# A change to a kernel

A Trainium2 kernel in raw Bass. Each change is traced through the code before it is run; then its result is given, and at the end why.

## The inputs

From the reference program:

~~~python
D_MODEL = 1024
BATCH = 1
SEQ = 256
DEPTH = 1
DEC_BATCH = 8
DEC_SEQ = 1
PAST_LEN = 1024
PAGE_SIZE = 128
H_A = 8
DH_A = 64
Q_BLOCK = 128
FORGET_BIAS = 7.0
H_B = 4
DK_B = 64
DV_B = 128
GLA_RANK = 16
GLA_TAU = 16.0
GLA_CHUNK = 64
N_EXPERTS = 32
TOP_K = 4
D_FF = 1024
SWIGLU_LIMIT = 7.0
SWIGLU_ALPHA = 1.702
MOE_BLOCK = 128
RMS_EPS = 1e-6
W_A = H_A * DH_A
WK_B = H_B * DK_B
WV_B = H_B * DV_B
IN_SIZES = (W_A, W_A, W_A, H_A, WK_B, WK_B, WV_B, WV_B, GLA_RANK, D_MODEL, D_MODEL)
D_IN = sum(IN_SIZES)
kernel_name = "fox_gla_parallel_moe_adaln_step"
_drawn_inputs = setup_inputs
def setup_inputs(seed: int = 0) -> dict:
    key = jax.random.key(seed)
    ks = jax.random.split(key, 40)
    n_pages = PAST_LEN // PAGE_SIZE
    n_phys = (DEC_BATCH * n_pages * 5) // 4
    f32 = jnp.float32
    def nrm(k, shape, scale):
        return jax.random.normal(k, shape, f32) * scale
    L = DEPTH
    d = D_MODEL
    inputs = {
        "x_prompt": nrm(ks[0], (BATCH, SEQ, d), 1.0),
        "x_sample": nrm(ks[1], (DEC_BATCH, DEC_SEQ, d), 1.0),
        "c_prompt": nrm(ks[2], (BATCH, d), 1.0),
        "c_sample": nrm(ks[3], (DEC_BATCH, d), 1.0),
        "cache_k": nrm(ks[4], (L, n_phys, PAGE_SIZE, H_A, DH_A), 1.0),
        "cache_v": nrm(ks[5], (L, n_phys, PAGE_SIZE, H_A, DH_A), 1.0),
        "cache_logf": jax.nn.log_sigmoid(FORGET_BIAS + nrm(ks[6], (L, n_phys, PAGE_SIZE, H_A), 1.0)),
        "state_gla": nrm(ks[7], (L, DEC_BATCH, H_B, DK_B, DV_B), 0.5),
        "page_table": jax.random.permutation(ks[8], n_phys)[:DEC_BATCH * n_pages]
                          .reshape(DEC_BATCH, n_pages).astype(jnp.int32),
        "g_mix": 1.0 + nrm(ks[9], (L, d), 0.01),
        "g_ffn": 1.0 + nrm(ks[10], (L, d), 0.01),
        "g_final": 1.0 + nrm(ks[11], (d,), 0.01),
        "w_ada": nrm(ks[12], (L, d, 6 * d), 0.5 * d ** -0.5),
        "b_ada": nrm(ks[13], (L, 6 * d), 0.01),
        "w_in": nrm(ks[14], (L, d, D_IN), d ** -0.5),
        "b_f": FORGET_BIAS + nrm(ks[15], (L, H_A), 0.5),
        "w_alpha": nrm(ks[16], (L, GLA_RANK, WK_B), GLA_RANK ** -0.5),
        "b_alpha": nrm(ks[17], (L, WK_B), 0.5),
        "g_gla": 1.0 + nrm(ks[18], (L, WV_B), 0.01),
        "w_branch": nrm(ks[19], (L, W_A + WV_B, d), W_A ** -0.5),
        "w_o": nrm(ks[20], (L, d, d), d ** -0.5),
        "w_router": nrm(ks[21], (L, d, N_EXPERTS), d ** -0.5),
        "b_router": nrm(ks[22], (L, N_EXPERTS), 0.01),
        "w_gu": nrm(ks[23], (L, N_EXPERTS, d, 2 * D_FF), d ** -0.5),
        "b_gu": nrm(ks[24], (L, N_EXPERTS, 2 * D_FF), 0.01),
        "w_d": nrm(ks[25], (L, N_EXPERTS, D_FF, d), D_FF ** -0.5),
        "b_d": nrm(ks[26], (L, N_EXPERTS, d), 0.01),
    }
    return inputs
def setup_inputs(seed=0):
    import zlib
    import numpy as np
    out = dict(_drawn_inputs(seed))
    spreads = {}
    factors = {'cache_k': 6.706,
     'cache_v': 5.467,
     'cache_logf': 200.0,
     'g_mix': 3.969,
     'g_ffn': 13.88,
     'g_final': 187.055,
     'g_gla': 30.05,
     'b_router': 24.821,
     'b_gu': 100.561,
     'b_d': 200.0}
    for name, (base, spread) in spreads.items():
        noise = np.random.default_rng([zlib.crc32(name.encode()), seed]).standard_normal(out[name].shape)
        drawn = base * np.exp(spread * noise) if base else spread * noise
        out[name] = __import__('jax').numpy.asarray(drawn.astype(out[name].dtype))
    for name, factor in factors.items():
        out[name] = (out[name] * factor).astype(out[name].dtype)
    return out
~~~

## The kernel

This version passes the check below. Parts that the changes do not touch are left out, as marked.

~~~python
from contextlib import ExitStack
import concourse.bass as bass
import numpy as np
from concourse import mybir
F32 = mybir.dt.float32
I32 = mybir.dt.int32
U32 = mybir.dt.uint32
ALU = mybir.AluOpType
ACT = mybir.ActivationFunctionType
AX_X = mybir.AxisListType.X
P = 128
D = 1024
KT = D // P
TP = 256
NS = 8
T = TP + NS
HA, DH = 8, 64
WA = HA * DH
HB, DK, DV = 4, 64, 128
CH = 64
NCH = TP // CH
PAGES, PAGE, N_PHYS = 8, 128, 80
NE, TOPK, FF = 32, 4, 1024
# ... lines 24 to 30 left out
EPS = 1e-6
# ... lines 32 to 39 left out
TOK_TILES = [(0, 128), (128, 128), (256, 8)]
# ... lines 41 to 45 left out
WIN = {"qa": (QA, 512), "ka": (KA, 512), "va": (VA, 512), "fqk": (QB, 512), "vb": (VB, 512),
# ... lines 47 to 49 left out
SLOT = 512 * KT
# ... lines 51 to 57 left out
VEC_ROWS = {"b_ada": (0, 48), "g_mix": (48, 8), "g_ffn": (56, 8), "g_final": (64, 8), "g_gla": (72, 4),
# ... lines 59 to 61 left out
def decoder_step(nc, x_prompt, x_sample, c_prompt, c_sample, cache_k, cache_v, cache_logf, state_gla,
# ... lines 63 to 66 left out
    with ExitStack() as ctx:
# ... lines 68 to 71 left out
        ps = ctx.enter_context(nc.psum_tensor("ps", [P, 8, 512], F32))
        ring = sb("ring", [P, SLOTS, SLOT])
        early = sb("early", [P, 2 * D + SLOT])
        zone = sb("zone", [P, 8656 + SLOT])
        spare_1024 = sb("spare_1024", [P, FF])
        ident = sb("ident", [P, P])
        ones = sb("ones", [P, P])
        before = sb("before", [P, P])
        after = sb("after", [P, P])
# ... lines 81 to 92 left out
        v_tok = sb("v_tok", [P, 2, WA])
        oT = sb("oT", [P, 4, T])
        attn = sb("attn", [P, 4, 384])
        gla_S = sb("gla_S", [P, NCH, 2, DV])
        f_tok = sb("f_tok", [P, 5, HA])
        dec_scores = sb("dec_scores", [P, HA * NS, PAGES])
        small = sb("small", [P, N_SMALL])
        rows_512 = sb("rows_512", [P, 512])
        def part(base, rows, off, *dims):
            n = int(np.prod(dims))
            ap = base[rows, off:off + n]
            if len(dims) == 2:
                return ap.rearrange("p (a b) -> p a b", b=dims[1])
            if len(dims) == 3:
                return ap.rearrange("p (a b c) -> p a b c", b=dims[1], c=dims[2])
            return ap
        def feature_columns(k):
            return slice((k // 2) * 2 * P + k % 2, (k // 2 + 1) * 2 * P, 2)
        ALLP = slice(0, P)
# ... lines 112 to 126 left out
        rbT = part(zone, ALLP, 5280, 4, T)
# ... lines 128 to 142 left out
        moving = part(zone, ALLP, 9424, HB, TP)
# ... lines 144 to 148 left out
        fT = part(attn_flat, slice(0, HA), 384, T)
        f_nabs = part(attn_flat, slice(0, HA), 648, T)
        alrT = part(attn_flat, slice(32, 48), 912, T)
        masked = rows_512[:, :]
        kd_tok = tok[:, 0, 0:512].rearrange("p (i c k) -> p i c k", i=2, c=NCH)
        stack = tok[:, 1:3, :].rearrange("p a b -> p (a b)").rearrange("p (c h v) -> p c h v", c=NCH, h=HB)
        c_rows = hT[0:9, :, :].rearrange("p a b -> p (a b)")[:, 0:D]
        junk = hT[:, :, :].rearrange("p a b -> p (a b)")[:, D + 64:2 * D + 64]
# ... lines 157 to 164 stand in the diff
        xg = part(zone, ALLP, 2112, KT, 4, CAP)
        gate_hid = part(zone, ALLP, 4160, 2 * FF)
        hid = part(zone, ALLP, 5184, FF)
        first_gate, first_sig = part(zone, ALLP, 4160, FF), spare_1024
        sig_ps = ps[:, 0:2, :].rearrange("p a b -> p (a b)")
        up_ps = ps[:, 2:4, :].rearrange("p a b -> p (a b)")
        b_gu_rows = part(zone, ALLP, 6208, 512)
        pick = part(zone, ALLP, 6720, 2, 4, PCAP)
        put = part(zone, ALLP, 7168, 3, 4, CAP)
        putT = part(zone, ALLP, 7936, 2, T)
        place = part(zone, ALLP, 8464, 3, NE)
        gates = part(zone, ALLP, 8560, 3, NE)
# ... lines 177 to 184 left out
        spare = {6: [[(gate_hid, 0, 2 * FF)], [(ye_tok[0], 0, FF), (ye_tok[1], FF, FF)]],
                 7: [[(zone, 0, 2 * FF)], [(oT_flat, 0, FF), (spare_1024, FF, FF)]]}
        def columns_in(homes, c):
            for home, c0, width in homes:
                if c0 <= c * 512 < c0 + width:
                    return home[:, c * 512 - c0:(c + 1) * 512 - c0]
        expert_row = dec_scores[:, :, :].rearrange("p a b -> p (a b)")[:, 0:4 * CAP].rearrange("p (e c) -> p e c", c=CAP)
        sample_acc = dec_scores[:, :, :].rearrange("p a b -> p (a b)")[:, 4 * CAP:4 * CAP + KT * NS].rearrange("p (k c) -> p k c", c=NS)
        at = [0]
        def tiny(rows, *dims):
            off = at[0]
            at[0] += int(np.prod(dims))
            assert at[0] <= N_SMALL, at[0]
# ... lines 198 to 203 stand in the diff
        qb_new = tiny(P, 2, NS, 2)
        s_new = tiny(P, HA, NS)
        f_diag = tiny(NS, HA, NS)
# ... lines 207 to 212 stand in the diff
        o_new = tiny(P, 4, NS)
        o_past = tiny(P, 4, NS)
        assert at[0] >= 512
        small_early = small[:, 0:512]
# ... lines 217 to 252 left out
        vector_full, vector_free = sem("vector_full"), sem("vector_free")
# ... lines 254 to 260 left out
        def sig(name):
            if name not in named:
                named[name] = sem("s_" + name)
            return named[name]
        v_index, a_index, q_index = {}, {}, {}
# ... lines 266 to 296 left out
        def load_pages(eng, item, half, done, slot_free):
            slot = landing[item][0]
            rows = (cache_k if item[0] == "K" else cache_v)[0].rearrange("n s h d -> n s (h d)")
# ... lines 300 to 303 left out
            for j, page in zip(order, pages):
                eng.dma_start(ring[:, slot, j * WA:(j + 1) * WA],
                              rows[bass.ds(page, 1), :, :].rearrange("a s c -> (a s) c")).then_inc(done, 16)
        block = ctx.enter_context(nc.Block())
        @block.tensor
        def _(pe):
            def vector_bank(ahead=0):
                n = len(v_index) + ahead
                if n >= 3:
                    pe.wait_ge(vector_free, n - 2)
                return ps[:, 2 + n % 3, :]
            def vector_filled(ins, name):
                ins.then_inc(vector_full, 1)
                v_index[name] = len(v_index) + 1
# ... lines 318 to 325 left out
            def from_vector(name):
                pe.wait_ge(vector_free, v_index[name])
            def from_scalar(name):
                pe.wait_ge(scalar_free, a_index[name])
# ... lines 330 to 334 left out
            def transpose(out, in_):
                n = in_.shape[0]
                return pe.transpose(out, in_, ident[0:n, 0:n])
            pe.wait_ge(sig("ones"), 1)
# ... lines 339 to 411 left out
            def project(item, col, width, name, last=False, free=True, halfway=None):
                w = slot_ap(item)[:, 0:WIN[item][1] * KT].rearrange("p (k c) -> p k c", k=KT)
                c0 = col - WIN[item][0]
# ... lines 415 to 470 left out
            for k in range(KT):
                pe.matmul(bank[0:HA, 0:T], w_f[:, k, :], hT[:, k, :], start=(k == 0), stop=(k == KT - 1),
                          skip_group_check=True)
                ins = pe.matmul(bank[32:48, 0:T], w_alr[:, k, :], hT[:, k, :], start=(k == 0), stop=(k == KT - 1),
                                skip_group_check=True)
# ... lines 476 to 543 left out
            def pair_scores(i):
                banks = [vector_bank(), vector_bank(ahead=1)]
                last = [None, None]
                for t in range(2):
                    c0, n = (0, P) if t == 0 else (P, 2 * P)
                    for f in range(2):
                        half = slice(64 * f, 64 * f + 64)
                        pe.matmul(banks[f][:, c0:c0 + n], qT[half, i, t * P:(t + 1) * P], kT[half, i, 0:n],
                                  start=True, stop=False)
                    for f in range(2):
                        half, row = slice(64 * f, 64 * f + 64), 64 * f + 2 * i + f
                        last[f] = pe.matmul(banks[f][:, c0:c0 + n], ident[half, row:row + 1].to_broadcast([64, P]),
                                            neg_cum[half, 0:n], start=False, stop=True)
                for f in range(2):
                    vector_filled(last[f], f"scores{2 * i + f}")
            def head_turn(h):
                pe.wait_ge(sig("probs"), h + 1)
                bank = scalar_bank()
# ... lines 562 to 583 stand in the diff
                if m == 0:
                    arrived(pe, item)
                project(item, WIN[item][0] + m * P, P, f"{item}_{m}", last=(m == 3))
            def cached_values(i):
                item, group = f"V{i}", i // 4
                arrived(pe, item)
                pe.wait_ge(*second_half_landed(item))
                v = slot_ap(item)[:, 0:PAGES * WA].rearrange("p (j c) -> p j c", j=PAGES)
                for n in range(PAGES):
                    b, j = page_of(item, n)
                    row = 32 * (b % 4)
                    ins = pe.matmul(ps[row:row + HA, 5 + group, :], dec_scores[:, b:HA * NS:NS, j], v[:, n, :],
                                    start=(j == 0), stop=(j == PAGES - 1), skip_group_check=True)
                release(ins, item)
# ... lines 598 to 606 left out
            for s in range(11):
                if s == 6:
                    cached_values(1)
                if s < HA and s % 2 == 0:
                    pair_scores(s // 2)
                if s == 1:
                    pe.wait_ge(sig("dec_max"), 1)
                    bank = vector_bank()
                    vector_filled(transpose(bank[0:64, 0:P], dec_max), "dec_maxT")
                if s == 3:
                    pe.wait_ge(sig("dec_diag"), 1)
                    bank = vector_bank()
# ... lines 619 to 627 stand in the diff
                elif s in (1, 3, 4):
# ... lines 629 to 641 stand in the diff
                for c in (2 * c2, 2 * c2 + 1):
                    for h in range(HB):
                        i, other = h // 2, 64 - 64 * (h % 2)
                        c0 = (c % 2) * 256 + i * DV
                        ins = pe.matmul(bank[other:other + 64, c0:c0 + DV], vbT[:, h, c * CH:(c + 1) * CH],
# ... lines 647 to 650 left out
            for i in range(2):
                banks, last = [vector_bank(), vector_bank(ahead=1)], [None, None]
                for c in range(NCH):
                    for f in range(2):
                        half, other = slice(64 * f, 64 * f + 64), slice(64 - 64 * f, 128 - 64 * f)
# ... lines 656 to 661 left out
            for i in range(2):
                for c in range(NCH):
                    for f in range(2):
                        half, other = slice(64 * f, 64 * f + 64), slice(64 - 64 * f, 128 - 64 * f)
                        c0 = (i * NCH + c) * 64
# ... lines 667 to 672 left out
            from_scalar("kd_tok1")
            for i in range(2):
                banks, last = [vector_bank(), vector_bank(ahead=1)], [None, None]
                for c in range(NCH):
                    for f in range(2):
                        half, other = slice(64 * f, 64 * f + 64), slice(64 - 64 * f, 128 - 64 * f)
                        last[f] = pe.matmul(banks[f][half, c * DV:(c + 1) * DV], kd_tok[other, i, c, :],
                                            stack[other, c, 2 * i + f, :], start=True, stop=True)
                for f in range(2):
                    vector_filled(last[f], f"kv{i}{f}")
# ... lines 683 to 702 stand in the diff
            pe.wait_ge(sig("values_cleared"), 2)
            state = slot_ap("state")[:, 0:NS * 2 * DV].rearrange("p (b i v) -> p b i v", b=NS, i=2)
            for b4 in range(2):
                for i in range(2):
                    for g in range(4):
                        c0 = (2 * b4 + i) * DV
                        ins = pe.matmul(ps[32 * g:32 * g + 2, 5, c0:c0 + DV], qb_new[:, i, 4 * b4 + g, :],
                                        state[:, 4 * b4 + g, i, :], start=True, stop=True, skip_group_check=True)
# ... lines 711 to 727 stand in the diff
            modulate(8, ps[:, 7, :], [0])
            gate_tile()
            modulate(8, ps[:, 7, :], [1, 2])
            gate_tile()
            modulate(8, ps[:, 7, :], [3])
            wb = [slot_ap(f"wb{n}")[:, 0:4096].rearrange("p (k c) -> p k c", k=4) for n in range(2)]
            def branch_tile(n, m):
                bank = vector_bank()
                for k in range(4):
                    ins = pe.matmul(bank[:, 0:T], wb[n][:, k, m * P:(m + 1) * P], (oT[:, :, :], obT)[n][:, k, :],
                                    start=(k == 0), stop=(k == 3))
                vector_filled(ins, f"y{n}_{m}")
# ... lines 740 to 743 left out
            for m in range(KT):
# ... lines 745 to 747 left out
                if m == 4:
                    pe.wait_ge(sig("w_r"), 32)
                    from_vector("modT2")
                    bank = vector_bank()
                    for k in range(KT):
                        rows = slice(NE * (k % 4), NE * (k % 4) + NE)
                        ins = pe.matmul(bank[rows, 0:9], w_r[:, k, :], modT[:, 24 + k, 0:9],
                                        start=(k < 4), stop=(k >= 4), skip_group_check=True)
                    vector_filled(ins, "shift_parts")
                if m == 5:
                    from_vector("shift_parts")
                    bank = vector_bank()
                    pe.matmul(bank[:, 0:NE], shift_parts[:, 0:1].to_broadcast([P, P]), row_in_32, start=True, stop=True)
# ... lines 761 to 767 stand in the diff
            wo = [slot_ap(f"wo{n}")[:, 0:4096].rearrange("p (k c) -> p k c", k=KT) for n in range(2)]
            pe.wait_ge(sig("wr_gain"), 1)
            pe.wait_ge(sig("sums_cleared"), 1)
            def raw_logits(numbers):
                pe.wait_ge(sig("x1"), numbers[-1] + 1)
                for k in numbers:
                    rows = slice(NE * (k % 4), NE * (k % 4) + NE)
                    pe.matmul(ps[rows, 5, 0:TP], wr_gain[:, k, :], xT[:, k, 0:TP],
                              start=(k < 4), stop=(k >= 4), skip_group_check=True)
                pe.wait_ge(sig("xs_gain"), numbers[-1] + 1)
                for k in numbers:
                    rows = slice(NE * (k % 4), NE * (k % 4) + NE)
# ... lines 780 to 821 left out
            def gate_bias(par, banks):
                for c in banks:
                    for j in range(2):
                        rows = slice(NE * c, NE * c + NE)
                        pe.matmul(ps[64 * j:64 * j + CAP, c, :], expert_row[rows, 2 * par + j, :],
                                  b_gu_rows[rows, :], start=True, stop=False,
                                  skip_group_check=True)
            pe.wait_ge(sig("rows_ready"), 1)
            pe.wait_ge(sig("b_gu_rows"), 64)
            pe.wait_ge(vector_free, len(v_index))
# ... lines 832 to 898 left out
            def gate_up(q, par, edge, cold, gone, half_by_half=False, between=None, by_tile=False, in_halves=False, units=False):
# ... lines 900 to 905 left out
                for k in range(KT):
# ... lines 907 to 921 left out
                    for c in order:
                        for j in range(2):
                            cols = slice(c * 512, (c + 1) * 512)
                            if in_spare:
                                rows = columns_in(spare[k][j], c)
                            elif units and (j, k) in unit:
                                rows = columns_in(unit[j, k], c)
                            else:
                                rows = w[:, j, cols] if by_tile else w_two[j][:, k % 2, cols]
# ... lines 931 to 942 left out
            def turn_last_hidden(rnd, q, n):
# ... lines 944 to 949 left out
                for k in range(2):
                    c0 = (n // 2) * 2 * P + k * P
# ... lines 952 to 1136 left out
        def _(act):
# ... lines 1138 to 1144 left out
            for name, (r0, n) in VEC_ROWS.items():
# ... lines 1146 to 1148 left out
                src = row(vectors[name], n // 2, 2 * P) if name != "g_final" else g_final.rearrange("(r p) -> r p", p=2 * P)
# ... lines 1150 to 1154 left out
            def take(name):
                act.wait_ge(scalar_full, a_index[name])
                return ps[:, (a_index[name] - 1) % 2, :]
            def copy_out(dst, name, rows=P, cols=T, func=ACT.Copy, scale=1.0):
                bank = take(name)
                src = bank[0:rows, 0:cols]
                if len(dst.shape) == 3:
                    src = src.rearrange("p (a b) -> p a b", b=dst.shape[2])
                nc.scalar.activation(dst, src, func, scale=scale).then_inc(scalar_free, 1)
# ... lines 1164 to 1178 left out
            nc.scalar.activation(rstd, rstd, ACT.Sqrt).then_inc(sig("x_rms"), 1)
            def take_rows(n, bank_no):
                act.wait_ge(sig(f"mod{n}_full"), 1)
                if n:
                    act.wait_ge(vector_full, v_index["o_past1" if n == 1 else "modT1"])
# ... lines 1184 to 1197 left out
            act.wait_ge(vector_free, v_index["shift1"])
# ... lines 1199 to 1242 left out
            def head_exp(h):
# ... lines 1244 to 1247 left out
                nc.scalar.activation(sc[:, P:3 * P], sc[:, P:3 * P], ACT.Exp,
                                     bias=row_max[:, 2 * h + 1:2 * h + 2],
                                     accum_out=row_sum[:, 2 * h + 1:2 * h + 2]).then_inc(sig("exps"), 1)
            def head_turned(h):
                if h >= 2 and h % 2 == 0:
                    act.wait_ge(sig("pv_even"), h // 2)
                if h >= 2 and h % 2 == 1:
                    act.wait_ge(vector_full, v_index[f"o{h // 2 - 1}"])
                copy_out(attn[:, 2 + h % 2, :], f"turned{h}", cols=3 * P)
            gate_names = [f"{item}_{m}" for item in ("ga0", "ga1", "gb0", "gb1") for m in range(4)]
            def take_gates(n, func=ACT.Sigmoid):
                for _ in range(n):
                    name = gate_names.pop(0)
                    m = 4 * int(name[2]) + int(name[4])
                    copy_out(gaT[m] if name[1] == "a" else gbT[:, m, :], name, func=func)
            act.wait_ge(sig("stored_early"), 16 * 6)
            take_gates(4)
            for s in range(HA + 1):
                if s == 4:
                    act.wait_ge(sig("dec_shift"), 1)
                    nc.scalar.activation(dec_scores[:, :, :], dec_scores[:, :, :], ACT.Exp)
                    nc.scalar.activation(s_new, s_new, ACT.Exp).then_inc(sig("dec_probs"), 1)
# ... lines 1270 to 1278 left out
            for c2 in range(2):
                bank = take(f"vb_tok{c2}")
                for f in range(2):
                    other = slice(64 - 64 * f, 128 - 64 * f)
                    for c in (2 * c2, 2 * c2 + 1):
                        ins = nc.scalar.activation(
                            stack[other, c, f:HB:2, :],
                            bank[other, (c % 2) * 256:(c % 2) * 256 + 256].rearrange("p (i v) -> p i v", v=DV), ACT.Copy)
                ins.then_inc(scalar_free, 1)
            for f in range(2):
                other = slice(64 - 64 * f, 128 - 64 * f)
                nc.scalar.activation(kd_tok[other, :, :, :].rearrange("p i c k -> p (i c k)"), take(f"kd_tok{f}")[other, :],
                                     ACT.Copy).then_inc(scalar_free, 1)
            act.wait_ge(scalar_free, a_index["ga1_3"])
# ... lines 1293 to 1303 stand in the diff
                    act.wait_ge(sig(x_ready), k + 1)
                    nc.scalar.activation(sq_zone[:, k % 4, :], xT[:, k, :], ACT.Square).then_inc(sig(sq_ready), 1)
            squares("x1", "x1_sq")
            act.wait_ge(*routed("x1_var"))
            nc.scalar.activation(x1_inv, x1_inv, ACT.Sqrt).then_inc(sig("x1_rms"), 1)
# ... lines 1309 to 1340 left out
            def take_last_hidden(rnd, q, n):
# ... lines 1342 to 1345 left out
                c0 = (n // 2) * 2 * P
                nc.scalar.activation(hidT[:, 2 * n:2 * n + 2, :].rearrange("p a b -> p (a b)"),
                                     ps[:, 6 + n % 2, c0:c0 + 2 * P], ACT.Copy).then_inc(sig("hid_taken" if n < 2 else "read"), 1)
            def last_sigmoid(rnd, q, n):
                cols = slice(n * 2 * P, (n + 1) * 2 * P)
# ... lines 1351 to 1370 left out
            def finish(rnd, q):
# ... lines 1372 to 1376 left out
                for t in range(2):
                    act.wait_ge(sig("x2_turned"), rnd * 3 + (t + 1))
                    nc.scalar.activation(squares_of[t], ps[:, 2 * t:2 * t + 2, :].rearrange("p a b -> p (a b)"),
                                         ACT.Square, accum_out=x2_ss[:, t:t + 1]).then_inc(sig("x2_sq"), 1)
# ... lines 1381 to 1437 left out
        def _(dve):
            steps = [0]
            def chain(ins):
                steps[0] += 1
                ins.then_inc(vstep, 1)
                dve.wait_ge(vstep, steps[0])
            def take(name):
                dve.wait_ge(vector_full, v_index[name])
                return ps[:, 2 + (v_index[name] - 1) % 3, :]
            def give(ins, name, then_read=False):
                ins.then_inc(vector_free, 1)
                if then_read:
                    dve.wait_ge(vector_free, v_index[name])
            V = nc.vector
            vec = {name: vecT[:, r0:r0 + n] for name, (r0, n) in VEC_ROWS.items()}
            def across(ap, n):
                return ap.unsqueeze(2).to_broadcast([ap.shape[0], ap.shape[1], n])
# ... lines 1455 to 1467 left out
            V.tensor_scalar(rstd, ssq, 1.0 / D, EPS, ALU.mult, ALU.add).then_inc(sig("x_var"), 1)
# ... lines 1469 to 1479 left out
            def modulation_half(half, name):
                first = KT * (1 - half)
                b = vec["b_ada"][:, first:first + KT].rearrange("p (q j) -> p q j", j=2)
                give(V.tensor_tensor(modT[:, first:first + KT, :].rearrange("p (q j) c -> p q j c", j=2),
                                     take(name)[:, 0:256].rearrange("p (j q c) -> p q j c", j=2, q=4)[:, :, :, 0:9],
                                     b.unsqueeze(3).to_broadcast([P, 4, 2, 9]), ALU.add),
                     name, then_read=True)
# ... lines 1487 to 1497 left out
            V.scalar_tensor_tensor(out=gain1[:, :, :], in0=modT[:, KT:2 * KT, :], scalar=1.0,
                                   in1=across(vec["g_mix"], 9), op0=ALU.add, op1=ALU.mult).then_inc(sig("gain1"), 1)
# ... lines 1500 to 1611 left out
            give(V.tensor_copy(past_lf, take("past_lf")[:, :].rearrange("p (a j) -> p a j", j=PAGES)), "past_lf",
                 then_read=True)
# ... lines 1614 to 1646 left out
            ds_ = dec_scores[:, :, :]
            chain(V.tensor_tensor(ds_, ds_, past_bias, ALU.add))
            chain(V.tensor_reduce(dec_max, ds_, AX_X, ALU.max))
            V.tensor_tensor(dec_max, dec_max, s_new.rearrange("p h b -> p (h b)"), ALU.max)\
                .then_inc(sig("dec_max"), 1)
# ... lines 1652 to 1657 left out
            def head_mask(h):
                bank = take(f"scores{h}")
                if h >= 2:
                    dve.wait_ge(scalar_full, a_index[f"turned{h - 2}"])
# ... lines 1662 to 1678 left out
            def mask_values(group):
                dve.wait_ge(*freed[f"V{4 * group + 3}"])
                V.tensor_tensor(masked.rearrange("p (h d) -> p h d", h=HA),
                                ps[:, 5 + group, :].rearrange("p (h d) -> p h d", h=HA),
                                across(head_of_row, DH), ALU.mult).then_inc(sig("masked"), 1)
# ... lines 1684 to 1688 left out
            inv = dec_inv.rearrange("p h b -> p (h b)")
            inv4 = dec_inv.rearrange("p (i f) b -> p i f b", f=2)
            for s in range(10):
                if s < HA:
                    head_mask(s)
                if s == 1:
                    bank = take("dec_maxT")
                    give(V.tensor_reduce(dec_m, bank[0:64, 0:P], AX_X, ALU.max), "dec_maxT", then_read=True)
                    V.tensor_scalar(dec_diag, ident[0:64, 0:64], dec_m, None, ALU.mult).then_inc(sig("dec_diag"), 1)
                if s == 3:
                    give(V.tensor_copy(dec_top, take("dec_top")[:, 0:64]), "dec_top", then_read=True)
                    V.tensor_tensor(ds_, ds_, dec_top.unsqueeze(2).to_broadcast([P, HA * NS, PAGES]), ALU.subtract)
                    V.tensor_tensor(s_new, s_new, dec_top.rearrange("p (h b) -> p h b", b=NS), ALU.subtract)\
                        .then_inc(sig("dec_shift"), 1)
                if s < HA:
# ... lines 1704 to 1713 stand in the diff
                        half = slice(64 * f, 64 * f + 64)
                        ins = V.tensor_tensor(o_new[half, :, :], vT[half, :, TP:T], p_new[half, :, f, :], ALU.mult)
                    chain(ins)
                if s % 2 == 1 and s >= 3:
# ... lines 1718 to 1723 stand in the diff
                if s == 8:
                    state_keys()
            dve.wait_ge(sig("v_stored"), 16)
            mask_values(0)
# ... lines 1728 to 1730 left out
            for i in range(2):
                for f in range(2):
                    other = slice(64 - 64 * f, 128 - 64 * f)
                    bank = take(f"A{i}{f}")
                    give(V.copy_predicated(moving[other, 2 * i + f, :].rearrange("p (c t) -> p c t", t=CH),
# ... lines 1736 to 1754 left out
            dve.wait_ge(vector_free, v_index["kv11"])
            state = slot_ap("state")[:, 0:NS * 2 * DV].rearrange("p (b i v) -> p b i v", b=NS, i=2)
            arrived(dve, "state")
            dve.wait_ge(sig("al_exp"), 4)
            chain(V.tensor_tensor(state, state, la_new.rearrange("p i b -> p b i").unsqueeze(3)
                                  .to_broadcast([P, NS, 2, DV]), ALU.mult))
            for f in range(2):
                half = slice(64 * f, 64 * f + 64)
                ins = V.tensor_copy(qb_new[half, :, :, f], qbT[half, :, TP:T])
            dve.wait_ge(sig("v_all"), 32)
            v_all = slot_ap("state")[:, NS * 2 * DV:2 * NS * 2 * DV].rearrange("p (b i v) -> p b i v", b=NS, i=2)
            chain(V.tensor_tensor(v_all, v_all, kbT[:, :, TP:T].rearrange("p i b -> p b i").unsqueeze(3)
# ... lines 1767 to 1798 stand in the diff
                give(V.tensor_tensor(hT[:, m, :], take(f"y0_{m}")[:, 0:T], gaT[m], ALU.mult), f"y0_{m}")
                if m == 0:
                    modulation(2)
                    chain(V.scalar_tensor_tensor(out=gain2[:, :, :], in0=modT[:, 32:32 + KT, :], scalar=1.0,
                                                 in1=across(vec["g_ffn"], 9), op0=ALU.add, op1=ALU.mult))
# ... lines 1804 to 1817 left out
            for m in range(KT):
                give(V.tensor_tensor(gbT[:, m, :], take(f"y1_{m}")[:, 0:T], gbT[:, m, :], ALU.mult), f"y1_{m}",
                     then_read=True)
# ... lines 1821 to 1828 left out
            for m in range(KT):
# ... lines 1830 to 1839 left out
                give(V.scalar_tensor_tensor(out=xT[:, m, 0:TP], in0=branch[:, 0:TP], scalar=modT[:, gate, 0:1],
                                            in1=xT[:, m, 0:TP], op0=ALU.mult, op1=ALU.add), f"out{m}",
                     then_read=True)
# ... lines 1843 to 1849 left out
            V.tensor_scalar(x1_inv, ps[:, 7, 0:3 + NS], 1.0 / D, EPS, ALU.mult, ALU.add).then_inc(routed("x1_var")[0], 1)
            dve.wait_ge(sig("x1_rms"), 1)
            V.reciprocal(x1_inv, x1_inv).then_inc(routed("x1_inv")[0], 1)
            dve.wait_ge(*routed("x1_inv"))
            dve.wait_ge(*routed("raw_summed"))
            for t in range(3):
                rows = TOK_TILES[t][1]
# ... lines 1857 to 1932 left out
            def last_swiglu(rnd, q):
                n = q * 2 + 1
                for part_no in range(4):
                    half, last = part_no // 2, part_no == 3
                    cols = slice(2 * P * part_no, 2 * P * part_no + 2 * P)
# ... lines 1938 to 2021 left out
            def finish(rnd, q):
# ... lines 2023 to 2035 left out
                V.tensor_tensor(sample_rows, new, across(vec["g_final"], NS), ALU.mult).then_inc(sig("x2_samples"), 1)
                for t in range(2):
                    dve.wait_ge(sig("x2_roots"), rnd * 3 + (t + 1))
                    chain(V.reciprocal(x2_inv[:, t:t + 1], x2_inv[:, t:t + 1]))
                    if t == 1:
                        dve.wait_ge(sig("x2_roots"), rnd * 3 + 3)
                        V.reciprocal(x2_inv[0:NS, 2:3], x2_inv[0:NS, 2:3]).then_inc(sig("x2_samples"), 1)
# ... lines 2043 to 2047 left out
            def rounds_and_gates():
# ... lines 2049 to 2060 left out
                V.tensor_tensor(gates, gates, across(rstd, NE), ALU.mult).then_inc(sig("gates"), 1)
# ... lines 2062 to 2075 left out
            with dve.If(rounds > 1):
                with dve.Fori(1, rounds) as rnd:
                    one_round(rnd)
                V.memset(eps_root, EPS).then_inc(sig("rounds_done"), 1)
        @block.sync
        def _(sp):
# ... lines 2082 to 2087 left out
            def load(item):
# ... lines 2089 to 2095 left out
                if item[0:3] == "ada":
                    a = int(item[3:])
                    part_no, kp = a // 4, a % 4
                    if part_no == 0:
                        c0 = D * (1 - a // 2)
                        sp.dma_start(dst[:, 0:4096].rearrange("p (k c) -> p k c", k=4),
                                     w_ada[0].rearrange("(k p) c -> p k c", p=P)[
                                         :, 4 * (a % 2):4 * (a % 2) + 4, c0:c0 + D]).then_inc(landed[s], 16)
# ... lines 2104 to 2113 left out
                elif item in WIN:
                    c0, n_cols = WIN[item]
                    for kk in range(2):
                        sp.dma_start(by_feature(dst[:, 0:n_cols * KT])[:, :, kk, :],
                                     w_in_rows[:, :, kk, c0:c0 + n_cols]).then_inc(landed[s], 16)
# ... lines 2119 to 2138 left out
            def store(dst, src):
                sp.dma_start(dst, src).then_inc(sig("stored_early"), 16)
            sp.dma_start(tok[:, 0:2, :], x_prompt[0].rearrange("(t p) d -> p t d", p=P)).then_inc(sig("x_tok"), 16)
            sp.dma_start(tok[0:NS, 2, :], x_sample.rearrange("b s d -> (b s) d")).then_inc(sig("x_tok"), 16)
            for item in ITEMS:
# ... lines 2144 to 2149 left out
                if item == "ga0":
                    sp.wait_ge(vector_free, v_index["f_tok"])
# ... lines 2152 to 2161 left out
            def load_spare(i, j, n):
                home, c0, width = spare[i][j][n]
                sp.dma_start(home[:, 0:width], gu[j, i // 2, :, i % 2, c0:c0 + width])\
                    .then_inc(sig("spares_landed"), 16)
            def load_unit(j, k):
                for home, c0, width in unit[j, k]:
                    sp.dma_start(home[:, 0:width], gu[4 * UNIT_QUAD + j, k // 2, :, k % 2, c0:c0 + width])\
                        .then_inc(sig("units_landed"), 16)
            def load_expert(kind, q, qq, par, edge, gone, phase_one=False, by_tile=False, units=False):
                for i in range(8 if kind == "gu" else 4):
                    number, slot, _ = expert_load(kind, i, q, par, edge, gone)
                    if units and i >= KT - 2:
# ... lines 2174 to 2180 stand in the diff
                            load_spare(6, 1, 1)
                        if i == 4:
                            sp.wait_ge(sig("mixed"), 1)
                        if i == 5:
                            load_spare(7, 0, 0)
# ... lines 2186 to 2266 left out
        def _(pool):
            nc.gpsimd.memset(ident[:, :], 0.0).then_inc(gstep, 1)
            nc.gpsimd.memset(ones[:, :], 1.0).then_inc(sig("ones"), 1)
            nc.gpsimd.memset(causal[:, :], 0.0).then_inc(gstep, 1)
            pool.wait_ge(gstep, 2)
            pool.wait_ge(sig("ones"), 1)
# ... lines 2273 to 2294 left out
            pool.wait_ge(vector_free, v_index["q_rows"])
# ... lines 2296 to 2302 left out
            pool.wait_ge(vector_free, v_index["vb_rows"])
# ... lines 2304 to 2308 left out
            for f in range(2):
                nc.gpsimd.dma_start(
                    slot_ap("state")[64 * f:64 * f + 64, NS * 2 * DV:2 * NS * 2 * DV]
# ... lines 2312 to 2317 left out
            nc.gpsimd.dma_start(gla_sample[0].rearrange("b (i f) k v -> (f k) (b i) v", f=2),
                                slot_ap("state")[:, 0:NS * 2 * DV].rearrange("p (a v) -> p a v", v=DV))\
                .then_inc(sig("state_stored"), 16)
            pool.wait_ge(vector_free, v_index["kv11"])
# ... lines 2322 to 2328 stand in the diff
            pool.wait_ge(sig("mixed"), 1)
            for c in range(4):
                nc.gpsimd.dma_start(b_gu_rows[NE * c:NE * c + NE, :], b_gu[0, :, c * 512:(c + 1) * 512])\
                    .then_inc(sig("b_gu_rows"), 16)
# ... lines 2333 to 2336 left out
_INS = ["x_prompt", "x_sample", "c_prompt", "c_sample", "cache_k", "cache_v", "cache_logf", "state_gla",
        "page_table", "g_mix", "g_ffn", "g_final", "w_ada", "b_ada", "w_in", "b_f", "w_alpha", "b_alpha",
        "g_gla", "w_branch", "w_o", "w_router", "b_router", "w_gu", "b_gu", "w_d", "b_d"]
_OUTS = [(1, TP, D), (NS, 1, D), (1, 1, TP, HA, DH), (1, 1, TP, HA, DH), (1, 1, TP, HA), (1, 1, HB, DK, DV),
# ... lines 2341 to 2355 left out
~~~

## The check

Each version is built for the chip and then run in the instruction-level simulator with its race detector on. The run must end, and the outputs must be finite and agree with the reference within bounds. A version can fail by a data race, a semaphore race, a deadlock, NaN or inf, wrong values, a read of memory that it has not written, or a refusal by the build. The simulator fills memory that was never written with NaN and refuses most reads of bytes that still belong to an earlier tile. The race detector takes semaphore waits and drains, with what follows from them, as order. Queue order serves between TensorE's matmuls and transposes, except in the row-tile case below; on another engine it does not order a compute instruction's write after an earlier compute instruction's read, whatever the distance. It also counts as data races, when nothing orders them, two engines on one PSUM bank and 32-partition quadrant, reads included; two matmuls from different row tiles of one tiling mode into one bank and quadrant; and two Pool instructions in which different Q7 cores both read or both write the same 16 partitions, the cores being counted from each operand's start partition. A wait on an engine's compute instruction covers its earlier compute instructions. Most reads of SBUF or PSUM bytes last written under another tensor's name are refused, padding included.

## Change 1, to the kernel above

~~~diff
--- before.py
+++ after.py
@@ -157,8 +157,8 @@
         rstd_diag = attn[:, 0, :].rearrange("p (t c) -> p t c", t=3)
         al_nabs = part(zone, ALLP, 8400, 2, T)
         new_rows = part(attn_flat, ALLP, 1024, 4, DV)
-        ob_sq = part(zone, ALLP, 2112, 4, T)
-        ob_rs = ob_sq
+        ob_tok = part(zone, ALLP, 2112, 8, DV)
+        ob_sq = part(zone, ALLP, 3136, 8 + 4, DV)
         obT = part(zone, ALLP, 0, 4, T)
         vb_rows = rows_512[0:NS, :]
         lf_rows = gla_S[0:NS * PAGES, :, :, :].rearrange("p a b c -> p (a b c)")
@@ -198,6 +198,7 @@
             return part(small, slice(0, rows), off, *dims)
         row_max = tiny(P, 16)
         row_sum = tiny(P, 16)
+        ob_rms = row_sum[:, 0:12]
         row_inv = tiny(P, 16)
         b_last = tiny(P, 2 * NCH)
         la_new = tiny(P, 2, NS)
@@ -207,6 +208,7 @@
         f_new = tiny(P, HA, NS)
         dec_max = tiny(P, HA * NS)
         dec_top = tiny(P, HA * NS)
+        dec_part = dec_max
         q_shift = dec_max[:, 0:36].rearrange("p (i c) -> p i c", c=9)
         dec_diag = tiny(HA * NS, HA * NS)
         dec_inv = tiny(P, HA, NS)
@@ -562,22 +564,19 @@
                 for j in range(3):
                     ins = transpose(bank[:, j * P:(j + 1) * P], attn[:, h % 2, j * P:(j + 1) * P])
                 scalar_filled(ins, f"turned{h}")
-            pv_bank = [None]
-            def head_values(h):
-                from_scalar(f"turned{h}")
-                if h % 2 == 0:
-                    pv_bank[0] = vector_bank()
-                half = slice(64 * (h % 2), 64 * (h % 2) + 64)
-                out = pv_bank[0][half, :]
-                pT = attn[:, 2 + h % 2, :]
-                v = v_tok[:, :, h * DH:(h + 1) * DH]
-                pe.matmul(out[:, 0:P], v[:, 0, :], pT[:, 0:P], start=True, stop=True)
-                pe.matmul(out[:, P:2 * P], v[:, 0, :], pT[:, P:2 * P], start=True, stop=False)
-                ins = pe.matmul(out[:, P:2 * P], v[:, 1, :], pT[:, 2 * P:3 * P], start=False, stop=True)
-                if h % 2 == 1:
-                    vector_filled(ins, f"o{h // 2}")
-                else:
-                    ins.then_inc(sig("pv_even"), 1)
+            def pair_values(i):
+                for f in range(2):
+                    from_scalar(f"turned{2 * i + f}")
+                bank = vector_bank()
+                for n, (t, c0) in enumerate(((0, 0), (0, P), (1, P))):
+                    for f in range(2):
+                        h, half = 2 * i + f, slice(64 * f, 64 * f + 64)
+                        ins = pe.matmul(bank[half, c0:c0 + P], v_tok[:, t, h * DH:(h + 1) * DH],
+                                        attn[:, 2 + f, n * P:(n + 1) * P], start=(n < 2), stop=(n != 1),
+                                        skip_group_check=True)
+                        if n == 2 and f == 0:
+                            ins.then_inc(sig("pv_even"), 1)
+                vector_filled(ins, f"o{i}")
             gate_tiles = [(item, m) for item in ("ga0", "ga1", "gb0", "gb1") for m in range(4)]
             def gate_tile():
                 item, m = gate_tiles.pop(0)
@@ -619,9 +618,6 @@
                     vector_filled(pe.matmul(bank[:, 0:64], ones[0:64, :], dec_diag, start=True, stop=True), "dec_top")
                 if s == 5:
                     pe.wait_ge(sig("dec_probs"), 1)
-                    bank = vector_bank()
-                    vector_filled(pe.matmul(bank[:, :], ones[:, :], dec_scores[:, :, :].rearrange("p a b -> p (a b)"),
-                                            start=True, stop=True), "dec_sums")
                     pe.wait_ge(sig("values_cleared"), 1)
                 if s in (0, 2):
                     gate_tile()
@@ -629,13 +625,16 @@
                     modulate(4, ps[:, 7, :], [{1: 0, 3: 1, 4: 2}[s]])
                 elif s in (5, 7, 8):
                     cached_values(s - 5)
+                if s == 5:
+                    pe.wait_ge(sig("dec_shift"), 2)
+                    bank = vector_bank()
+                    vector_filled(pe.matmul(bank[:, 0:HA * NS], ones[:, :], dec_part, start=True, stop=True), "dec_sums")
                 if s in (7, 8):
                     gate_tile()
                 if 1 <= s <= HA:
                     head_turn(s - 1)
                 if s % 2 == 1 and 3 <= s < HA + 3:
-                    head_values(s - 3)
-                    head_values(s - 2)
+                    pair_values((s - 3) // 2)
             pe.wait_ge(sig("vb_tok_free"), 1)
             for c2 in range(2):
                 bank = scalar_bank()
@@ -683,20 +682,34 @@
                 cached_values(4 + i)
             cached_values(6)
             gate_tile()
-            def gla_output(h):
-                other = slice(64 - 64 * (h % 2), 128 - 64 * (h % 2))
+            def gla_outputs(g):
                 bank = vector_bank()
-                for c in range(NCH):
-                    rows = other if c == 0 else ALLP
-                    ins = pe.matmul(bank[:, c * CH:(c + 1) * CH], stack[rows, c, h, :],
-                                    moving[rows, h, c * CH:(c + 1) * CH], start=True, stop=True)
-                vector_filled(ins, f"ob{h}")
+                other = slice(64 - 64 * g, 128 - 64 * g)
+                for i in range(2):
+                    h = 2 * i + g
+                    for t in range(2):
+                        c0 = (2 * i + t) * DV
+                        for c in (2 * t, 2 * t + 1):
+                            rows, tokens = other if c == 0 else ALLP, slice(CH * (c % 2), CH * (c % 2) + CH)
+                            ins = pe.matmul(bank[tokens, c0:c0 + DV], moving[rows, h, c * CH:(c + 1) * CH],
+                                            stack[rows, c, h, :], start=True, stop=True, skip_group_check=True)
+                vector_filled(ins, f"ob{g}")
+            def turn_outputs():
+                pe.wait_ge(sig("ob_var_scaled"), 2)
+                for g in range(2):
+                    bank = vector_bank()
+                    for n in range(4):
+                        ins = transpose(bank[:, n * P:(n + 1) * P], ob_tok[:, 4 * g + n, :])
+                    vector_filled(ins, f"obT{g}")
+                bank = vector_bank()
+                for n in range(4):
+                    ins = transpose(bank[:, n * P:(n + 1) * P], new_rows[:, n, :])
+                vector_filled(ins, "ob_new")
             pe.wait_ge(sig("qe"), 1)
             from_vector("kv11")
-            for h in range(HB):
-                if h == 2:
-                    cached_values(7)
-                gla_output(h)
+            gla_outputs(0)
+            cached_values(7)
+            gla_outputs(1)
             turn_values(1)
             gate_tile()
             pe.wait_ge(sig("state_new"), 1)
@@ -711,17 +724,8 @@
             ins.then_inc(sig("new_rows_full"), 1)
             freed["state"] = (sig("new_rows_full"), 1)
             gate_tile()
-            pe.wait_ge(sig("new_rows_taken"), 1)
-            bank = vector_bank()
-            for n in range(4):
-                ins = transpose(bank[:, n * P:(n + 1) * P], new_rows[:, n, :])
-            vector_filled(ins, "ob_new")
             modulate(4, ps[:, 7, :], [3])
-            pe.wait_ge(sig("ob_sq"), 1)
-            for h in range(HB):
-                bank = vector_bank()
-                vector_filled(pe.matmul(bank[:, 0:T], ones[:, :], ob_sq[:, h, :], start=True, stop=True),
-                              f"ob_ss{h}")
+            turn_outputs()
             gate_tile()
             turn_modulation(1)
             gate_tile()
@@ -761,7 +765,7 @@
                     vector_filled(pe.matmul(bank[0:NS, NE:2 * NE], shift_parts[:, 1:9], row_in_32, start=True,
                                             stop=True), "shift_logits")
             arrived(pe, "wb1")
-            pe.wait_ge(sig("gla_done"), 1)
+            from_vector("ob_new")
             for m in range(KT):
                 branch_tile(1, m)
             arrived(pe, "wo0")
@@ -1293,11 +1297,17 @@
             for off in (6336, 1056):
                 late = part(zone, ALLP, off, 2 * T)
                 nc.scalar.activation(late, late, ACT.Sigmoid)
-            take_gates(3)
+            take_gates(2)
+            act.wait_ge(vector_free, v_index["ob1"])
+            nc.scalar.activation(ob_sq[:, 0:8, :], ob_tok, ACT.Square).then_inc(sig("ob_squares_root"), 1)
+            take_gates(1)
+            act.wait_ge(sig("new_rows_taken"), 1)
+            nc.scalar.activation(ob_sq[:, 8:12, :], new_rows, ACT.Square).then_inc(sig("ob_squares_root"), 1)
+            act.wait_ge(sig("ob_var_scaled"), 1)
+            nc.scalar.activation(ob_rms, ob_rms, ACT.Sqrt).then_inc(sig("ob_squares_root"), 1)
+            take_gates(1)
             take_rows(1, 7)
-            act.wait_ge(vector_free, v_index[f"ob_ss{HB - 1}"])
-            nc.scalar.activation(ob_rs, ob_rs, ACT.Sqrt).then_inc(sig("ob_rms"), 1)
-            take_gates(5)
+            take_gates(4)
             take_rows(2, 7)
             def squares(x_ready, sq_ready):
                 for k in range(KT):
@@ -1704,10 +1714,8 @@
                     head_norm(s)
                 if s == 5:
                     bank = take("dec_sums")
-                    dve.wait_ge(sig("dec_probs"), 1)
-                    give(V.tensor_reduce(inv, bank[:, :].rearrange("p (a j) -> p a j", j=PAGES), AX_X, ALU.add),
+                    give(V.tensor_tensor(inv, bank[:, 0:HA * NS], s_new.rearrange("p h b -> p (h b)"), ALU.add),
                          "dec_sums", then_read=True)
-                    chain(V.tensor_tensor(inv, inv, s_new.rearrange("p h b -> p (h b)"), ALU.add))
                     chain(V.reciprocal(inv, inv))
                     p_new = s_new.rearrange("p (i f) b -> p i f b", f=2)
                     for f in range(2):
@@ -1718,6 +1726,8 @@
                     i = (s - 3) // 2
                     give(V.tensor_copy(oT[:, i, 0:TP], take(f"o{i}")[:, 0:TP]), f"o{i}")
                 if s == 4:
+                    dve.wait_ge(sig("dec_probs"), 1)
+                    V.tensor_reduce(dec_part, ds_, AX_X, ALU.add).then_inc(sig("dec_shift"), 1)
                     decayed_rows()
                 if s == 6:
                     state_queries()
@@ -1767,32 +1777,39 @@
                                   .to_broadcast([P, NS, 2, DV]), ALU.mult))
             V.tensor_tensor(state, state, v_all, ALU.add).then_inc(sig("state_new"), 1)
             mask_values(1)
-            for h in range(HB):
-                give(V.tensor_copy(obT[:, h, 0:TP], take(f"ob{h}")[:, 0:TP]), f"ob{h}")
+            for g in range(2):
+                give(V.tensor_copy(ob_tok[:, 4 * g:4 * g + 4, :], take(f"ob{g}").rearrange("p (n v) -> p n v", v=DV)), f"ob{g}")
             add_values(1)
             chain(V.tensor_tensor(o_new, o_new, o_past, ALU.add))
             for f in range(2):
                 half = slice(64 * f, 64 * f + 64)
                 ins = V.tensor_tensor(oT[half, :, TP:T], o_new[half, :, :], inv4[half, :, f, :], ALU.mult)
             ins.then_inc(sig("oT"), 1)
+            dve.wait_ge(sig("ob_squares_root"), 1)
+            V.tensor_reduce(ob_rms[:, 0:8], ob_sq[:, 0:8, :], AX_X, ALU.add)
             dve.wait_ge(sig("new_rows_full"), 1)
             V.tensor_copy(new_rows, ps[:, 5, :].rearrange("p (n v) -> p n v", v=DV)).then_inc(sig("new_rows_taken"), 1)
+            dve.wait_ge(sig("ob_squares_root"), 2)
+            chain(V.tensor_reduce(ob_rms[:, 8:12], ob_sq[:, 8:12, :], AX_X, ALU.add))
+            V.tensor_scalar(ob_rms, ob_rms, 1.0 / DV, EPS, ALU.mult, ALU.add).then_inc(sig("ob_var_scaled"), 1)
+            dve.wait_ge(sig("ob_squares_root"), 3)
+            chain(V.reciprocal(ob_rms, ob_rms))
+            V.tensor_tensor(ob_tok, ob_tok, across(ob_rms[:, 0:8], DV), ALU.mult)
+            V.tensor_tensor(new_rows, new_rows, across(ob_rms[:, 8:12], DV), ALU.mult).then_inc(sig("ob_var_scaled"), 1)
+            def gated(h, src, cols):
+                in_rows = [ap.rearrange("p (b4 g) -> p b4 g", g=4) if cols.start else ap
+                           for ap in (obT[:, h, cols], rbT[:, h, cols])]
+                return V.scalar_tensor_tensor(out=in_rows[0], in0=src, scalar=vec["g_gla"][:, h:h + 1], in1=in_rows[1],
+                                              op0=ALU.mult, op1=ALU.mult)
+            for g in range(2):
+                bank = take(f"obT{g}")
+                for i in range(2):
+                    ins = gated(2 * i + g, bank[:, i * TP:(i + 1) * TP], slice(0, TP))
+                give(ins, f"obT{g}")
             bank = take("ob_new").rearrange("p (b4 i g x) -> p b4 i g x", b4=2, i=2, g=4)
-            for i in range(2):
-                for f in range(2):
-                    ins = V.tensor_copy(obT[:, 2 * i + f, TP:T].rearrange("p (b4 g) -> p b4 g", g=4), bank[:, :, i, :, f])
-            give(ins, "ob_new", then_read=True)
-            V.tensor_tensor(ob_sq, obT, obT, ALU.mult).then_inc(sig("ob_sq"), 1)
             for h in range(HB):
-                give(V.tensor_scalar(ob_rs[:, h, :], take(f"ob_ss{h}")[:, 0:T], 1.0 / DV, EPS, ALU.mult, ALU.add),
-                     f"ob_ss{h}", then_read=(h == HB - 1))
-            dve.wait_ge(sig("ob_rms"), 1)
-            chain(V.reciprocal(ob_rs, ob_rs))
-            chain(V.tensor_tensor(obT, obT, ob_rs, ALU.mult))
-            for h in range(HB):
-                ins = V.scalar_tensor_tensor(out=obT[:, h, :], in0=obT[:, h, :], scalar=vec["g_gla"][:, h:h + 1],
-                                             in1=rbT[:, h, :], op0=ALU.mult, op1=ALU.mult)
-            ins.then_inc(sig("gla_done"), 1)
+                ins = gated(h, bank[:, :, h // 2, :, h % 2], slice(TP, T))
+            give(ins, "ob_new")
             modulation(1)
             dve.wait_ge(scalar_free, a_index["gb1_3"])
             for m in range(KT):
@@ -2174,7 +2191,7 @@
                         continue
                     if phase_one and edge:
                         if i == 2:
-                            sp.wait_ge(sig("gla_done"), 1)
+                            sp.wait_ge(vector_free, v_index["ob_new"])
                             sp.wait_ge(sig("gla_stored"), 32)
                             load_spare(6, 0, 0)
                             load_spare(6, 1, 0)
@@ -2322,7 +2339,7 @@
             for i in range(2):
                 nc.gpsimd.dma_start(gla_prompt[0, 0, 2 * i:2 * i + 2].rearrange("f k v -> (f k) v"),
                                     gla_S[:, NCH - 1, i, :]).then_inc(sig("gla_stored"), 16)
-            pool.wait_ge(vector_free, v_index[f"ob{HB - 1}"])
+            pool.wait_ge(vector_free, v_index["ob1"])
             nc.gpsimd.dma_start(w_r.rearrange("p (u k) e -> p u (k e)", k=2),
                                 w_router[0].rearrange("(u p k) e -> p u (k e)", p=P, k=2)).then_inc(sig("w_r"), 16)
             nc.gpsimd.dma_start(b_r, b_router[0].partition_broadcast(P)).then_inc(sig("w_r"), 16)
~~~

### Trace

1. Hunks in order.
- `ob_tok` at zone 2112 (8×128), `ob_sq` at zone 3136 (12×128); `ob_rs` goes.
- `ob_rms = row_sum[:, 0:12]`; `dec_part = dec_max`.
- `head_values` becomes `pair_values`: halves interleaved in one vector bank; `pv_even`, `o{i}`.
- The `dec_sums` matmul moves after `cached_values(0)`, reads `dec_part`, waits `dec_shift` 2.
- `gla_outputs(g)` gives token-major banks `ob0`, `ob1`; `turn_outputs` gives `obT0`, `obT1`, `ob_new`, waits `ob_var_scaled` 2.
- PE drops the `new_rows_taken` and `ob_sq` waits and the `ob_ss` banks; `gla_done` becomes `from_vector("ob_new")`.
- ACT: two Squares and a Sqrt on `ob_squares_root`; `take_rows(1, 7)` one gate later.
- DVE: `inv` from the new bank; reduce into `dec_part`; new norm, `gated`.
- SP waits `ob_new`, Pool waits `ob1`.

2. Zone offsets. `ob_tok` spans 2112..3136, `ob_sq` 3136..4672. The old `ob_sq` ended at 2112 + 4·264 = 3168, so 3168..4672 is newly written. `obT` (0..1056), `late` (1056..1584, 6336..6864) and `rbT` (5280..6336) lie outside. Most of the other zone views (within lines 112-148) are left out. All are views of the tensor `zone`, so no name changes. The spare load into `gate_hid` (4160 on) follows `vector_free` at `ob_new`, which follows both reduces of `ob_sq`.

3. `pair_values`. Do two groups in one bank clear each other's bits? n=0 writes columns 0:128 with start and stop; n=1 columns 128:256 with start; n=2 adds. f=0 writes partitions 0-63, f=1 partitions 64-127. The Trainium skill, "PSUM — Partial Sum Buffer", says a start clears only the quadrants written, so f=1 leaves f=0's bits. Operands use all 128 rows: column tiles only. `pv_even` counts 1..4 as before; PE waits both `turned` names, and `turned{2i+2}` is filled at s=2i+3 after `head_turn`, before `pair_values(i)`, as the old order had it. ACT's `head_turned(2i+2)` waits `pv_even` i+1, which of ACT's copies needs none later than `turned{2i+1}`: no cycle.

4. `dec_part`. DVE s=4 waits `dec_probs` 1, which sits on ACT's second Exp and covers the first. It overwrites `dec_max`, read by PE's transpose at s=1; DVE's `take("dec_maxT")` ordered that read. PE s=5 waits `dec_shift` 2. Increments: s=3 gives 1, s=4 gives 2, both on DVE; the second follows `dec_probs`, which follows ACT's wait for 1, so each wait has one increment that meets it. `q_shift` aliases the same bytes; its uses are left out. The value is unchanged: sum over pages first, over partitions second. `s_new` is read at s=5 after the s=4 wait.

5. Is there a cycle at DVE s=4? ACT at s=4 needs `dec_shift` 1 (DVE s=3), then emits `dec_probs` at once. DVE has issued `head_mask(4)` and `head_norm(4)` before its wait, and the old code waited at s=5 likewise after its norm. ACT reaches its Exp at the top of s=4, before anything of head 4. Vector bank order stays `scores4/5`, `dec_sums`, `o1` on both sides; closed.

6. `gla_outputs(0)`. `other` = 64:128. i=0, t=0: c=0 uses rows 64:128 (K=64, row tile at 64), output partitions 0:64, columns 0:128. c=1 uses 128 rows, output 64:128. t=1: c=2, c=3 use 128 rows, columns 128:256. i=1: c=0 again rows 64:128, partitions 0:64, columns 256:384. Both K=64 matmuls share one row tile. For g=1 both use rows 0:64, in another bank. The grouping by parity keeps row tiles 0 and 64 apart. The K=128 matmuls all start at row 0 in their own tiling mode. No bank conflict under the stated rule. All 128×512 words are written.

7. Layout. Block n = 2i+t of bank g holds head 2i+g, tokens 128t on. After transposing, `obT{g}` columns i·256 + t·128 hold those tokens, and `gated(2*i+g, bank[:, i*TP:(i+1)*TP], ...)` reads them in order. Norm is per token over 128 values, a row of `ob_tok`. For `new_rows`, n = 2·b4+i, partition 32g+f; transposed view `(b4 i g x)` with x = h%2, i = h//2, token 4·b4+g. `in1` `rbT` is SBUF, `in0` PSUM: one PSUM input. Values agree.

8. Unused rows of `new_rows`. The copy read all of bank 5 before, after `values_cleared` 2. Squares, Sqrt and reciprocal now touch those rows: the sum plus EPS is positive, so finite data stays finite; transposed they land in unread columns.

9. Semaphore chain. ACT Square 1 waits `vector_free` at `ob1` (covers `ob0`), gives 1. DVE waits 1, reduces, waits `new_rows_full`, copies, `new_rows_taken` 1. ACT Square 2 gives 2. DVE `chain` reduce covers the first reduce; `tensor_scalar` gives `ob_var_scaled` 1; Sqrt gives 3; reciprocal chained; two multiplies give 2; PE turns. Each increment depends on the previous wait; no ambiguous count. The in-place multiplies follow ACT's reads through the wait for 3. `ob_rms` overwrites `row_sum`: ACT's writes precede Square 1; DVE's own earlier reads in `head_norm` lie before several `chain` waits.

10. Scalar banks. Number the last eight gates G1..G8. PE printed: one after `cached_values(6)`, one after `turn_values(1)`, one after `new_rows_full`, then `turn_outputs`, then at least four. Gates at s=0, 2 (count lines partly left out), 7, 8 precede. After `turn_outputs` the printed gates are: two in the hunk, two at lines 728-731, four in all. So G1..G4 precede it, G4 being the one after `new_rows_full`, G3 after `turn_values(1)`, G2 after `cached_values(6)`. ACT takes G1, G2, Square 1, G3, Square 2, Sqrt, G4. G3 is filled before the state matmuls, G4's fill needs G2 freed. Nothing ACT needs before Sqrt lies behind `turn_outputs`. `modulate(4, ..., [3])` precedes it; `take_rows(1, 7)` waits `o_past1`, filled earlier. `turn_modulation(1)` comes after G5; ACT takes the rows before G5. No deadlock.

11. Removed waits. PE's `new_rows_taken` wait guarded bank 5 and `new_rows`; `ob_var_scaled` 2 follows it. Between lie a gate and a bank 7 matmul only. `rbT` and `obT`: the old first write of `obT` came after `take("ob0")`; now later. DVE's old `ob_rms` wait implied ACT had taken G1..G3 and the rows; the wait for 3 still covers G1..G3 and the `late` sigmoids. `modulation(1)` takes its own bank. `modulate(8, ps[:, 7, :])` against ACT's read of bank 7 follows `turn_modulation(1)`, whose body is left out. Pool's `ob1` is the give of the last output bank, as `ob3` was.

12. Legality. ACT Square on 3-D SBUF views and Sqrt on [128, 12] are plain; both reduces give [P, 8] and [P, 4] from the X axis. Matmul outputs start at partition 0 or 64 with 64 stationary columns.

13. Weighing. No printed line gives a fault. The riskiest new access is the pair of K=64 matmuls sharing a bank in `gla_outputs`, closed by `other = slice(64 - 64 * g, 128 - 64 * g)`, one row tile per bank. Residual risk lies in zone 3168..4672 and `q_shift`, some of whose other users are left out. The forecast is a pass.

Verdict before the run: it passes the check (chance of passing: 66 in 100).

### Result

The version passed the check. It also gave the right result on a Trainium2 chip.

## Why change 1 passed

A near version failed with a data race:

~~~text
PsumBankConflict: PSUM bank conflict (core 0): PE WRITE(ps) and the earlier PE WRITE(ps) both use PSUM bank 2, partitions 0-31, and nothing orders them: the earlier instruction is PE instruction #697 and engine PE is only synchronized with PE instructions through #672. PSUM collision: two Tensor Engine matmuls from different row tiles (stationary operands at SBUF partitions 64 and 0, tiling mode 64x64) write the same PSUM bank quadrant (partitions 0-63 and 0-63) without ordering. The PE array runs different row tiles of one tiling mode concurrently; on trn2 this is NRT error 1004 (PSUM_COLLISION) at 4 or more fp32 columns per matmul and silently wrong sums at 1-2 columns.
[cut]
~~~

From that version to this one:

~~~diff
--- before.py
+++ after.py
@@ -685,9 +685,9 @@
             def gla_outputs(g):
                 bank = vector_bank()
-                for f in range(2):
-                    h = 2 * g + f
-                    other = slice(64 - 64 * f, 128 - 64 * f)
+                other = slice(64 - 64 * g, 128 - 64 * g)
+                for i in range(2):
+                    h = 2 * i + g
                     for t in range(2):
-                        c0 = (2 * f + t) * DV
+                        c0 = (2 * i + t) * DV
                         for c in (2 * t, 2 * t + 1):
                             rows, tokens = other if c == 0 else ALLP, slice(CH * (c % 2), CH * (c % 2) + CH)
@@ -1804,6 +1804,6 @@
             for g in range(2):
                 bank = take(f"obT{g}")
-                for f in range(2):
-                    ins = gated(2 * g + f, bank[:, f * TP:(f + 1) * TP], slice(0, TP))
+                for i in range(2):
+                    ins = gated(2 * i + g, bank[:, i * TP:(i + 1) * TP], slice(0, TP))
                 give(ins, f"obT{g}")
             bank = take("ob_new").rearrange("p (b4 i g x) -> p b4 i g x", b4=2, i=2, g=4)
~~~

The weakest place is `gla_outputs(g)`, which puts two heads into one PSUM bank. For `c == 0` the matmul contracts over 64 partitions only (`rows = other`). Its stationary operand `moving[rows, h, 0:64]` is 64×64 and it writes partitions 0-63. The old `gla_output(h)` was safe because each head had its own `vector_bank()` fill, so each fill held only one 64-row matmul, and `vector_bank()` waits for `vector_free` before it reuses a bank.

The rule is in the Trainium skill, "PSUM — Partial Sum Buffer", and the message agrees with it: two TensorE writes from different row tiles of one tiling mode must not share a bank and quadrant unordered. Queue order does not separate them.

The near version had `h = 2 * g + f` with `other = slice(64 - 64 * f, 128 - 64 * f)`. There f=0 used rows 64:128 into columns 0:128, and f=1 used rows 0:64 into columns 256:384 of the same bank, both on partitions 0-63. The message names no source line, but "partitions 64 and 0, tiling mode 64x64" and outputs "0-63 and 0-63" fit this pair, and the diff that cures the failure changes no other TensorE lines. That version on a chip: not run.

This version sets `other = slice(64 - 64 * g, 128 - 64 * g)` once per bank, with `h = 2 * i + g`, so both 64-row matmuls use one row tile. `gated(2 * i + g, ...)` reads the heads in that order.

The trace in hindsight. Step 6 decided it: both 64-row matmuls of a bank share one row tile, and step 13 named the same `other` line that separates this version from the failing one. Step 12 is too wide in one sentence: 64 stationary columns holds for `pair_values` and `gla_outputs`, while the `dec_sums` matmul (`ones[:, :]`) and the transposes in `turn_outputs` have 128, which the build also accepted.

Some steps rested on left-out lines. Step 2 did not see the left-out zone views over 3168..4672, and step 4 did not see the uses of `q_shift`. Steps 5 and 9 assumed the left-out parts of the ACT loop and `head_norm`. Step 10 numbered the gates with five of the sixteen `gate_tile()` calls unprinted. Step 11 did not see `turn_modulation`. The pass settles these for this run: no race on those bytes or on bank 7, and no deadlock over the scalar banks.

To carry over. When a change packs several heads into one PSUM bank, list every matmul that contracts over fewer than 128 partitions, with its operand start partition and output quadrants. Those of one tiling mode that write the same bank and quadrant with no wait or explicit drain between them must share one row tile, even when their columns are disjoint.
